# A change to a kernel

A Trainium2 kernel in Tile. Each change is traced through the code before it is run; then its result is given, and at the end why.

## The inputs

From the reference program:

~~~python
D_MODEL = 1024
BATCH = 1
SEQ = 2048
DEPTH = 1
N_META = 16
SSM_WIDTH = D_MODEL // 2
SSM_GROUP = 16
SSM_GROUPS = SSM_WIDTH // SSM_GROUP
SSM_STATE = 64
MLSTM_WIDTH = D_MODEL // 2
MLSTM_HEADS = 4
MLSTM_HEAD_DIM = MLSTM_WIDTH // MLSTM_HEADS
MLSTM_CHUNK = 64
QK_CONV = 4
FFN_DIM = 2816
FFN_CONV = 3
NORM_EPS = 1e-6
PAD_LOG_INPUT_GATE = -1e4
IN_WIDTHS = (SSM_WIDTH, MLSTM_WIDTH, MLSTM_WIDTH, MLSTM_WIDTH, MLSTM_WIDTH, MLSTM_HEADS, MLSTM_HEADS, D_MODEL, D_MODEL)
IN_SPLITS = tuple(int(s) for s in np.cumsum(IN_WIDTHS)[:-1])
N_IN = int(sum(IN_WIDTHS))
kernel_name = 'hybrid_s5_mlstm_gated_trunk'
~~~

The reference program's inputs, by name, type and shape:

~~~text
x: float32 [1, 2048, 1024]
meta_tokens: float32 [16, 1024]
g_mix_pre: float32 [1, 1024]
g_mix_post: float32 [1, 1024]
w_in: float32 [1, 1024, 4616]
b_gates: float32 [1, 8]
ssm_lambda_re: float32 [1, 32, 64]
ssm_lambda_im: float32 [1, 32, 64]
ssm_b_re: float32 [1, 32, 64, 16]
ssm_b_im: float32 [1, 32, 64, 16]
ssm_c_re: float32 [1, 32, 16, 64]
ssm_c_im: float32 [1, 32, 16, 64]
ssm_d: float32 [1, 32, 16]
ssm_log_dt: float32 [1, 32]
w_ssm_glu: float32 [1, 512, 512]
w_qk_conv: float32 [1, 4, 1024]
b_qk_conv: float32 [1, 1024]
g_head_norm: float32 [1, 512]
w_branch_ssm: float32 [1, 512, 1024]
w_branch_mlstm: float32 [1, 512, 1024]
w_out: float32 [1, 1024, 1024]
g_ffn_pre: float32 [1, 1024]
g_ffn_post: float32 [1, 1024]
w_ffn_gate: float32 [1, 1024, 2816]
w_ffn_up: float32 [1, 1024, 2816]
w_ffn_conv: float32 [1, 3, 2816]
b_ffn_conv: float32 [1, 2816]
w_ffn_down: float32 [1, 2816, 1024]
~~~

## The kernel

This version passes the check below. Parts that the changes do not touch are left out, as marked.

~~~python
import math
from contextlib import ExitStack
import concourse.bass as bass
import concourse.tile as tile
from concourse import mybir
from concourse._compat import with_exitstack
from concourse.masks import make_identity
F32 = mybir.dt.float32
F32R = mybir.dt.float32r
I32 = mybir.dt.int32
AF = mybir.ActivationFunctionType
ALU = mybir.AluOpType
# ... lines 13 to 15 left out
NM = 16
D = 1024
KD = 8
FF = 2816
NF = 22
# ... lines 21 to 24 left out
PS_BUFS = {"mm": 2, "ac": 4, "tp": 2}
# ... lines 26 to 29 left out
        self.pl, self.prefix, self.bufs = pl, prefix, bufs
    def tile(self, shape, dt, tag, name):
        return self.pl.tile(shape, dt, tag=self.prefix + tag, name=name, bufs=self.bufs)
def tok_tiles():
    yield 0, 0, NM
    for i in range(16):
        yield i + 1, NM + 128 * i, 128
# ... lines 37 to 46 left out
):
    nc = tc.nc
    S, V, G, P, T = nc.scalar, nc.vector, nc.gpsimd, nc.sync, nc.tensor
    def pool(stack, name, bufs=1, side=None, space=None):
# ... lines 51 to 53 left out
        if space is not None:
# ... lines 55 to 71 left out
    y_d = dp.tile([NF, 128, 2048], F32, name="y_d")
    s_d = dp.tile([8, 4, 128, 11, 128], F32, name="s_d")
    wt_d = dp.tile([2, 4, 128, 11, 256], F32, name="wt_d")
    yo_d = dp.tile([16, 128, 512], F32, name="yo_d")
# ... lines 76 to 84 left out
    S.activation(neghalf[:, 1:2], neghalf[:, 0:1], AF.Copy)
    def bcast_row(dst, src_row):
        P.dma_start(out=dst, in_=src_row.partition_broadcast(dst.shape[0]))
    def rstd_of(pl, ssq, rows, n, scale):
        ms = pl.tile([128, n], F32, tag="ms", name="ms")
        V.tensor_scalar(ms[:rows], ssq[:rows], scale, EPS, ALU.mult, ALU.add)
        rs = pl.tile([128, n], F32, tag="rs", name="rs")
        G.tensor_tensor(rs[:rows], ms[:rows], neghalf[:rows, :n], ALU.pow)
        return rs
# ... lines 94 to 98 left out
        P.dma_start(out=g3, in_=g_ffn_pre)
        P.dma_start(out=cwf, in_=conv_f)
        P.dma_start(out=cbf, in_=b_f)
    def norm_rows(t, pl, t0, rows, post=None):
        xt, hs = t[:, 0:D], t[:, D:2 * D]
        if post is None:
# ... lines 105 to 116 left out
        rs = rstd_of(pl, ssq, rows, 1, 1.0 / D)
        V.tensor_scalar(hs[:rows], xt[:rows], rs[:rows], None, ALU.mult)
    def norm_cols(t, t0, rows):
# ... lines 120 to 122 left out
        for q in range(8 // per):
            tp = pst("tp", [128, per, rows])
            for j in range(per):
                k = q * per + j
                T.transpose(tp[:, j, :], hs[:rows, k * 128:(k + 1) * 128], ident[:rows, :rows])
            ks = slice(q * per, q * per + per)
            V.tensor_tensor(hr[:, ks, :rows], tp, g3[:, ks].unsqueeze(2).to_broadcast([128, per, rows]), ALU.mult)
        P.dma_start(out=h2_d[:, :, t0:t0 + rows], in_=hr[:, :, :rows])
    def split_w(pl, ws, n, scale=1.0):
        wh = pl.tile([128, n], F32R, tag="wh", name="wh")
        wl = pl.tile([128, n], F32R, tag="wl", name="wl")
        S.activation(wh, ws, AF.Copy, scale=scale)
# ... lines 135 to 139 left out
    def load_w(pl, src, n, scale=1.0):
        ws = pl.tile([128, n], F32, tag="ws", name="ws")
        P.dma_start(out=ws, in_=src)
# ... lines 143 to 146 left out
    def mm3(ps, lh, ll, rh, rl, first, last):
        T.matmul(out=ps, lhsT=lh, rhs=rh, start=first, stop=False)
        T.matmul(out=ps, lhsT=lh, rhs=rl, start=False, stop=False)
        T.matmul(out=ps, lhsT=ll, rhs=rh, start=False, stop=last)
    def mm3x(ps, lh, ll, rh, rl, first, last):
        T.matmul(out=ps, lhsT=lh, rhs=rh, start=first, stop=False, skip_group_check=True)
# ... lines 153 to 158 left out
    def pst(tag, shape):
        return psp.tile(shape, F32, tag=tag, name=tag, bufs=PS_BUFS[tag])
# ... lines 161 to 171 left out
    tiles = list(tok_tiles())
    with ExitStack() as phV:
# ... lines 174 to 177 left out
        P.dma_start(out=g1, in_=g_mix_pre)
        vh1 = [dw.tile([128, D], F32R, tag="wh", name="vh1") for _ in range(2)]
        vl1 = [dw.tile([128, D], F32R, tag="wl", name="vl1") for _ in range(2)]
# ... lines 181 to 183 left out
        def split(hi, lo, w):
            S.activation(hi, w, AF.Copy)
            V.tensor_tensor(lo, w, hi.bitcast(F32), ALU.subtract)
        def v_weights(k):
# ... lines 188 to 190 left out
            split(vh0[:, k:k + 2, 8:264], vl0[:, k:k + 2, 8:264], ws[:, :, 0:256])
            v1 = lambda t: t[k // 4].rearrange("p (k n) -> p k n", k=4)[:, k % 4:k % 4 + 2]
            split(v1(vh1), v1(vl1), ws[:, :, 256:512])
        def h_piece(c0, n, k0, nk):
            xs = ap_.tile([128, 576], F32, tag="xs", name="xs", bufs=3)[:, :nk * n].rearrange("p (k c) -> p k c", k=nk)
            P.dma_start(out=xs, in_=h0_t[k0 * 128:(k0 + nk) * 128, c0:c0 + n].rearrange("(k p) c -> p k c", k=nk))
            for i in range(nk):
                k = k0 + i
                dh, dl = hTh[:, k, c0:c0 + n], hTl[:, k, c0:c0 + n]
                S.activation(dh, xs[:, i], AF.Copy, scale=g1[:, k:k + 1])
# ... lines 201 to 209 left out
        def v_tile(i, t0, rows):
            R = slice(0, rows)
            p0 = pst("mm", [128, 264])
            p1 = pst("ac", [128, 256])
# ... lines 214 to 218 left out
            S.activation(ev[R, 0:264], p0[R], AF.Copy, scale=RS[R, i:i + 1])
# ... lines 220 to 225 left out
        P.dma_start(out=wg, in_=w_g.rearrange("(k p) n -> p k n", k=KD))
        split(vh0[:, :, 0:8], vl0[:, :, 0:8], wg)
# ... lines 228 to 233 left out
        for c in range(5):
# ... lines 235 to 238 left out
            while ti < 17 and tiles[ti][1] + tiles[ti][2] <= end:
# ... lines 240 to 243 left out
        tpr = pst("tp", [17, 128])
# ... lines 245 to 247 left out
        P.dma_start(out=rs_d, in_=rsr)
        bcast_row(rb[:, 0:NM], rs_d[0:1, 0:NM])
        P.dma_start(out=rb[:, NM:L], in_=rs_d[1:17, :].rearrange("a t -> (a t)").partition_broadcast(128))
    def v_round(pl, dst, src):
        V.tensor_scalar(dst, src, MAGIC, None, ALU.add)
        V.tensor_scalar(dst, dst, MAGIC, None, ALU.subtract)
    def v_exp(pl, xin, n, pre):
# ... lines 255 to 271 left out
        for src in (n1, nn):
            V.tensor_scalar(src, src, 127.0, 8388608.0, ALU.add, ALU.mult)
            ii = t("ii", I32)
            V.tensor_copy(ii, src)
# ... lines 276 to 304 left out
    def dense_tiles(m, pieces=TN, tags=("mm",)):
        wh, wl = load_w(dw, w_m[m], D)
        for i, (n0, n) in enumerate(pieces):
            ps = pst(tags[i % len(tags)], [128, n])
            for k in range(KD):
                mm3(ps, wh[:, k], wl[:, k], hTh[:, k, n0:n0 + n], hTl[:, k, n0:n0 + n], k == 0, k == KD - 1)
            yield n0, n, ps
    TG = [(NM - 2 + 410 * i, 410) for i in range(5)]
    def dense_gate(m, pl, dst):
        for n0, n, ps in dense_tiles(m, TG):
# ... lines 315 to 317 left out
            P.dma_start(out=dst[:, n0:n0 + n], in_=ev[:, :n])
    def dense_u(m, pl):
        for n0, n, ps in dense_tiles(28 + m, [(344 * i, 344) for i in range(6)], ("ac", "mm")):
            if n0 % 1032 == 0:
                ut = pl.tile([128, 8, 129], F32, tag="ut", name="ut")
            c0 = (n0 % 1032) // 8
            V.tensor_tensor(ut[:, :, c0:c0 + 43], ps.rearrange("p (c j) -> p j c", j=8),
# ... lines 325 to 330 left out
    def ssm(pl):
        def load_blk(blk):
# ... lines 333 to 336 left out
            for dst, src in ((wi, win_d), (tt, tt_d), (w1, wo1_d)):
                P.dma_start(out=dst.rearrange("p g c -> p (g c)"), in_=src[blk])
# ... lines 339 to 343 left out
        for blk in range(8):
            wi, tt, w1, et, ug = nxt
            for g in range(4):
# ... lines 347 to 360 left out
                vp = pst("ac", [128, C8])
                T.matmul(out=vp, lhsT=wi[:, g, :], rhs=ug[:, g, :])
                vs = pl.tile([128, C8], F32, tag="vs", name="vs")
                S.activation(vs[0:64], vp[64:128], AF.Copy)
                S.activation(vs[64:128], vp[0:64], AF.Copy)
# ... lines 366 to 376 left out
                S.activation(xs[0:64, 1:C8], xr[64:128, 0:C8 - 1], AF.Copy)
                S.activation(xs[64:128, 1:C8], xr[0:64, 0:C8 - 1], AF.Copy)
                V.tensor_tensor(xs[:, 1:C8], xs[:, 1:C8], ssf[:, 0:C8 - 1], ALU.mult)
                V.tensor_tensor(xc[:, 1:C8], xc[:, 1:C8], xs[:, 1:C8], ALU.subtract)
                yp = pst("ac", [128, C8])
# ... lines 382 to 384 left out
                S.activation(yo, yp, AF.Copy)
# ... lines 386 to 388 left out
    def dense_qk(m, pl, wt, bt):
        prev = None
        for n0, n, ps in dense_tiles(m):
            buf = pl.tile([128, 3 + 414], F32, tag="buf", name="buf", bufs=3)
            if prev is None:
# ... lines 394 to 406 left out
    def mlstm(pl):
# ... lines 408 to 411 left out
        for c, t0, rows in tok_tiles():
# ... lines 413 to 424 left out
            sp_ = pst("ac", [rows, 4, rows])
# ... lines 426 to 432 left out
            tp = pst("tp", [rows, 4, 128])
            for h in range(4):
                T.transpose(tp[:, h, :], kt[:, h, R], ident)
            kw = pl.tile([128, 4, 128], F32, tag="kw", name="kw")
            V.tensor_tensor(kw[R], tp, colv(W_t)[R].unsqueeze(2).to_broadcast([rows, 4, 128]), ALU.mult)
            if cst is not None:
# ... lines 439 to 443 left out
            dn = pl.tile([128, 4], F32, tag="dn", name="dn")
            junk = pl.tile([128, 128], F32, tag="junk", name="junk")
            tots = []
            for hp_ in range(2):
                tot = pst("ac", [rows, 2, 129])
                for i in range(2):
                    h = hp_ * 2 + i
                    T.matmul(out=tot[:, i, :], lhsT=arg[R, h, R], rhs=vt[R, h, :], start=True, stop=cst is None)
                    if cst is not None:
                        T.matmul(out=tot[:, i, :], lhsT=qs[:, h, R], rhs=cst[:, h, :], start=False, stop=True)
                S.activation(dn[R, hp_ * 2:hp_ * 2 + 2], tot[:, :, 128], AF.Abs)
# ... lines 455 to 457 left out
                tots.append(tot)
            V.tensor_tensor(dn[R], dn[R], colv(EM_t)[R], ALU.max)
            V.reciprocal(dn[R], dn[R])
            ms = pl.tile([128, 4], F32, tag="ms", name="ms")
            V.tensor_tensor(ms[R], dn[R], dn[R], ALU.mult)
            V.tensor_tensor(ms[R], ms[R], ssq[R], ALU.mult)
            V.tensor_scalar(ms[R], ms[R], 1.0 / 128, EPS, ALU.mult, ALU.add)
            rs = pl.tile([128, 4], F32, tag="rs", name="rs")
            G.tensor_tensor(rs[R], ms[R], neghalf[R, 0:4], ALU.pow)
            V.tensor_tensor(rs[R], rs[R], dn[R], ALU.mult)
            yb = pl.tile([128, 512], F32, tag="yb", name="yb")
            for h in range(4):
                V.scalar_tensor_tensor(yb[R, h * 128:(h + 1) * 128], tots[h // 2][:, h % 2, 0:128], rs[R, h:h + 1],
                                       ghb[R, h * 128:(h + 1) * 128], ALU.mult, ALU.mult)
            P.dma_start(out=yb_d[t0:t0 + rows, :], in_=yb[R])
            if c < 16:
                cn = pl.tile([128, 4, 129], F32, tag="cst", name="cst")
                for hp_ in range(2):
                    cp = pst("ac", [128, 2, 129])
# ... lines 477 to 479 left out
                    if cst is None:
# ... lines 481 to 499 left out
    with ExitStack() as phG:
# ... lines 501 to 527 left out
        for r0, c0, c1 in ((128, 1, 17), (NM, 0, 1)):
            V.scalar_tensor_tensor(lf[:r0, :, c0:c1], f3[:r0, :, c0:c1], 0.0, q3[:r0, :, c0:c1], ALU.min,
                                   ALU.subtract)
            V.tensor_copy(li[:r0, :, c0:c1], gb_[:r0, 0:4, c0:c1])
        tpr = pst("tp", [68, 2, 128])
# ... lines 533 to 544 left out
        tpc = pst("tp", [1, 2, 68])
# ... lines 546 to 562 left out
        dm = pst("ac", [128, 2, 68])
# ... lines 564 to 566 left out
        mc = pst("ac", [68, 2])
# ... lines 568 to 577 left out
        P.dma_start(out=nmx_d, in_=nmx)
        em = gw.tile([68, 128], F32, name="em")
        V.tensor_tensor(em, b, mx, ALU.add)
        S.activation(em, em, AF.Exp, scale=-1.0)
        V.tensor_scalar(em, em, QK_GAIN, None, ALU.mult)
        wr = gw.tile([68, 128], F32, name="wr")
        S.activation(wr, A, AF.Exp, bias=nmE)
        tb = pst("tp", [128, 3, 68])
# ... lines 586 to 592 left out
    with ExitStack() as phS:
# ... lines 594 to 597 left out
        P.dma_start(out=lre, in_=lam_re)
        P.dma_start(out=lim, in_=lam_im)
        P.dma_start(out=ldt, in_=log_dt)
# ... lines 601 to 624 left out
        def powers(pl, Xc, Xs, top):
            n = 1
            while n < top:
# ... lines 628 to 662 left out
        den, t1, t2 = t32("den"), t32("t1"), t32("t2")
        V.tensor_tensor(den, lre, lre, ALU.mult)
        V.tensor_tensor(t1, lim, lim, ALU.mult)
        V.tensor_tensor(den, den, t1, ALU.add)
        V.reciprocal(den, den)
        zre, zim = t32("zre"), t32("zim")
        V.tensor_tensor(t1, nr, lre, ALU.mult)
        V.tensor_tensor(t2, abi, lim, ALU.mult)
        V.tensor_tensor(t1, t1, t2, ALU.add)
        V.tensor_tensor(zre, t1, den, ALU.mult)
        V.tensor_tensor(t1, abi, lre, ALU.mult)
        V.tensor_tensor(t2, nr, lim, ALU.mult)
        V.tensor_tensor(t1, t1, t2, ALU.subtract)
        V.tensor_tensor(zim, t1, den, ALU.mult)
# ... lines 677 to 689 left out
        for dst, src in ((Bt, sb), (Bs, sb_sw), (Ct, sc), (Cs, sc_sw)):
            P.dma_start(out=dst, in_=src)
# ... lines 692 to 705 left out
        P.dma_start(out=dcol[112:128, :], in_=ssm_d)
        dd = big("dd", "x2")
        V.tensor_tensor(dd, bc(dcol), ident[:, 112:128].unsqueeze(1).to_broadcast([128, 32, 16]), ALU.mult)
        for blk in range(8):
# ... lines 710 to 715 left out
            def comb(dst, pa, ca, pb, cb, eng):
                tmp = sw.tile(shp, F32, tag="cmb", name="cmb")
                eng.tensor_tensor(dst, pa, ca, ALU.mult)
                eng.tensor_tensor(tmp, pb, cb, ALU.mult)
                eng.tensor_tensor(dst, dst, tmp, ALU.subtract)
# ... lines 721 to 725 left out
            tpw = pst("tp", [128, 4, 128])
            kp = pst("ac", [128, 4, 16])
# ... lines 728 to 732 left out
            S.activation(wi, tpw.rearrange("p g c -> p (g c)"), AF.Copy)
# ... lines 734 to 737 left out
            if blk % 2:
                tps = []
                for hf in range(2):
                    tps.append(pst("ac", [128, 4, 128]))
# ... lines 742 to 745 left out
                for b2 in range(2):
                    ttt = sw.tile([128, 4, 16, 8], F32, tag="ttt", name="ttt")
                    for hf in range(2):
                        S.activation(ttt[:, :, :, hf * 4:hf * 4 + 4],
                                     tps[hf].rearrange("p j (b g h) -> p b g h j", b=2, g=4)[:, b2], AF.Copy)
# ... lines 751 to 762 left out
        P.dma_start(out=wt, in_=conv_qk)
        P.dma_start(out=bt, in_=b_qk)
# ... lines 765 to 770 left out
    def mk_tile(dt=F32):
        return mk.tile([128, 4 * 520], dt, tag="mk", name="mk", bufs=3)
# ... lines 773 to 775 left out
    for b in range(4):
# ... lines 777 to 780 left out
        blkC.append((ts, n, pieces, rowt))
    ya = {}
    def tr4(src, t0, rows):
        yt = cz.tile([128, 520], F32, tag="ya", name="yt", bufs=2)[:, :512]
        P.dma_start(out=yt[:rows], in_=src[t0:t0 + rows, :])
        tp = pst("tp", [128, 4, rows])
        for j in range(4):
            T.transpose(tp[:, j, :], yt[:rows, j * 128:(j + 1) * 128], ident[:rows, :rows])
        return tp
    def front_a(b):
        cs, nc_ = (1, 65) if b == 0 else (2 + 64 * b, 64)
        if b % 2:
            yaT, yah, yal = t4(0).bitcast(F32), t4(1), t4(2)
        else:
            yaT, yah, yal = (mk_tile(d).rearrange("p (m w) -> p m w", m=4) for d in (F32, F32R, F32R))
        w = 8 * nc_
        for m in range(4):
# ... lines 798 to 802 left out
            S.activation(yah[:, m, :w], yaT[:, m, :w], AF.Copy)
# ... lines 804 to 819 left out
    def t4(i):
        return c1.tile([128, 4, 514], F32R, tag=f"t{i}", name=f"t{i}")
    yb2, y2 = {}, {}
    def glu(b):
        ts, n, pieces, rowt = blkC[b]
        yaT, yah, yal = ya[b]
        y2h, y2l = t4(4), t4(5)
        for m in range(4):
# ... lines 828 to 830 left out
            for p0, pn in pieces:
                ps = pst("mm", [128, pn])
# ... lines 833 to 837 left out
                S.activation(y2h[:, m, p0:p0 + pn], tg[:, :pn], AF.Copy)
                V.tensor_tensor(y2l[:, m, p0:p0 + pn], tg[:, :pn], y2h[:, m, p0:p0 + pn].bitcast(F32), ALU.subtract)
        y2[b] = (y2h, y2l)
    def front_b(b):
        ts, n, pieces, rowt = blkC[b]
        ybh, ybl = t4(6), t4(7)
        for c0, rows in rowt:
            cl = slice(c0, c0 + rows)
            ot = cz.tile([128, 4, 128], F32, tag="ot", name="ot", bufs=3)
            P.dma_start(out=ot[:, :, :rows], in_=o_d[:, :, ts + c0:ts + c0 + rows].rearrange("m p t -> p m t"))
            tp = tr4(yb_d, ts + c0, rows)
            V.scalar_tensor_tensor(ot[:, :, :rows], ot[:, :, :rows], 1.0, tp, ALU.add, ALU.mult)
            S.activation(ybh[:, :, cl], ot[:, :, :rows], AF.Copy)
            V.tensor_tensor(ybl[:, :, cl], ot[:, :, :rows], ybh[:, :, cl].bitcast(F32), ALU.subtract)
        yb2[b] = (ybh, ybl)
    mg = {}
    def branches(b):
# ... lines 855 to 857 left out
        mh, ml = [t4(8), t4(9)], [t4(10), t4(11)]
        for m in range(8):
# ... lines 860 to 864 left out
            for p0, pn in pieces:
                pc = slice(p0, p0 + pn)
                pb = pst("mm", [128, pn])
# ... lines 868 to 870 left out
                pa = pst("ac", [128, pn])
# ... lines 872 to 876 left out
                S.activation(mhm, gat[:, 0, pc], AF.Copy)
# ... lines 878 to 881 left out
    def out_proj(b):
# ... lines 883 to 885 left out
        for nh in range(2):
            pss = {}
            for i, (c0, rows) in enumerate(rowt):
                pss[i] = pst("mm" if rows == 2 else "ac", [rows, 512])
            for k in range(KD):
                if k % 2 == 0:
                    ws = dw.tile([128, D], F32, tag="ws", name="ws")
                    P.dma_start(out=ws.rearrange("p (k n) -> p k n", k=2),
                                in_=w_out[k * 128:(k + 2) * 128, nh * 512:(nh + 1) * 512].rearrange(
# ... lines 895 to 897 left out
                for i, (c0, rows) in enumerate(rowt):
                    mm3(pss[i], mh[k // 4][:, k % 4, c0:c0 + rows], ml[k // 4][:, k % 4, c0:c0 + rows], wh, wl,
                        k == 0, k == KD - 1)
            for i, (c0, rows) in enumerate(rowt):
                o = cp.tile([128, 512], F32, tag="o0", name="o0", bufs=OB)
                if b == 3 and nh and i % 2:
                    V.tensor_copy(o[:rows], pss[i])
                else:
                    S.activation(o[:rows], pss[i], AF.Copy)
                os_[i, nh] = o
                if b == 3:
                    P.dma_start(out=o3_d[i * 128:(i + 1) * 128, nh * 512:(nh + 1) * 512], in_=o)
        op[b] = os_
    def out_post(b, i):
        ts, n, pieces, rowt = blkC[b]
        c0, rows = rowt[i]
        o2 = [op[b][i, nh] for nh in range(2)]
        ssq = cp.tile([128, 2], F32, tag="ssq2", name="ssq2", bufs=4)
        for nh in range(2):
            jk = cp.tile([128, 512], F32, tag="jk", name="jk", bufs=2)
            S.activation(jk[:rows], o2[nh][:rows], AF.Square, accum_out=ssq[:rows, nh:nh + 1])
        sq = cp.tile([128, 1], F32, tag="sq", name="sq", bufs=4)
        V.tensor_tensor(sq[:rows], ssq[:rows, 0:1], ssq[:rows, 1:2], ALU.add)
        rs = rstd_of(cp, sq, rows, 1, 1.0 / D)
        src = meta[14:16, :] if rows == 2 else x[ts + c0 - NM:ts + c0 - NM + rows, :]
        for hh in range(2):
            cs_ = slice(hh * 512, hh * 512 + 512)
            xt = cp.tile([128, 512], F32, tag="xh", name="xh", bufs=3)
            P.dma_start(out=xt[:rows], in_=src[:, cs_])
            o = o2[hh]
            V.scalar_tensor_tensor(o[:rows], o[:rows], rs[:rows], g2b[:rows, cs_], ALU.mult, ALU.mult)
            V.tensor_tensor(o[:rows], o[:rows], xt[:rows], ALU.add)
            P.dma_start(out=h1_d[ts + c0:ts + c0 + rows, cs_], in_=o[:rows])
    def norm_block(b, pl):
        for c0, rows in blkC[b][3]:
            t = mk_tile()
            norm_rows(t, pl, blkC[b][0] + c0, rows)
            norm_cols(t, blkC[b][0] + c0, rows)
    WX = (514, 512)
    def op_load(p, hf, half):
        w = WX[p]
        t = mk_tile()[:, 0:4 * w].rearrange("p (k c) -> p k c", k=2)
        ks = slice(4 * half + 2 * hf, 4 * half + 2 * hf + 2)
        if p == 0:
            G.memset(t[:, :, 0:2], 0.0)
            P.dma_start(out=t[:, :, 2:2 * w], in_=h2_d[:, ks, 14:14 + 2 * w - 2])
        else:
            P.dma_start(out=t, in_=h2_d[:, ks, 1040:1040 + 2 * w])
        return t[:, :, 0:w], t[:, :, w:2 * w]
    def op_split(op, p, hf, src):
        hi, lo = (o[:, 2 * hf:2 * hf + 2, 0:WX[p]] for o in op)
        S.activation(hi, src, AF.Copy)
        V.tensor_tensor(lo, src, hi.bitcast(F32), ALU.subtract)
    def ops_first(p):
        op = {n: (t4(2 * i), t4(2 * i + 1)) for i, n in enumerate((1, 6, 2, 7))}
        for hf in range(2):
            b11, b12 = op_load(p, hf, 0)
            op_split(op[1], p, hf, b11)
            b21, b22 = op_load(p, hf, 1)
            V.tensor_tensor(b11, b12, b11, ALU.subtract)
            V.tensor_tensor(b12, b22, b12, ALU.subtract)
            V.tensor_tensor(b22, b22, b11, ALU.subtract)
            op_split(op[6], p, hf, b22)
            op_split(op[2], p, hf, b21)
            op_split(op[7], p, hf, b12)
        return op
    def ops_second(p, op, last):
        op.update({5: (t4(8), t4(9)), 4: (t4(10), t4(11)), 3: last()})
        for hf in range(2):
            b11, b12 = op_load(p, hf, 0)
            b21, b22 = op_load(p, hf, 1)
            V.tensor_tensor(b11, b12, b11, ALU.subtract)
            op_split(op[5], p, hf, b11)
            V.tensor_tensor(b12, b22, b11, ALU.subtract)
            V.tensor_tensor(b21, b21, b12, ALU.subtract)
            op_split(op[4], p, hf, b21)
            op_split(op[3], p, hf, b22)
    def sums_piece(hf):
        t1, t2 = (mk_tile()[:, 0:2048].rearrange("p (k c) -> p k c", k=2) for _ in range(2))
        for t, k0 in ((t1, 2 * hf), (t2, 4 + 2 * hf)):
            P.dma_start(out=t, in_=h2_d[:, k0:k0 + 2, 1040:2064])
        b11, b12, b21, b22 = t1[:, :, 0:512], t1[:, :, 512:1024], t2[:, :, 0:512], t2[:, :, 512:1024]
        V.tensor_tensor(b11, b12, b11, ALU.subtract)
        V.tensor_tensor(b12, b22, b12, ALU.subtract)
# ... lines 982 to 987 stand in the diff
        src = {1: h2_d[:, 0:4, 1040:1552], 2: h2_d[:, 4:8, 1040:1552], 3: h2_d[:, 4:8, 1552:2064],
               5: t13_d[:, :, 0:512], 7: t13_d[:, :, 512:1024], 4: t42_d[:, :, 0:512], 6: t42_d[:, :, 512:1024]}[n]
        t = mk_tile()[:, 0:2048].rearrange("p (k c) -> p k c", k=4)
        P.dma_start(out=t, in_=src)
        op[n] = tiles
        for hf in range(2):
            op_split(op[n], 1, hf, t[:, 2 * hf:2 * hf + 2])
    def down_weight_sums(nh, k):
        kn = min(2, 11 - k)
        t = mk_tile()[:, 0:kn * 1024].rearrange("p (k b n) -> p k b n", k=kn, b=4)
        for h in range(2):
# ... lines 999 to 1019 stand in the diff
    def weight_op(out_, n, pl, tag, src):
        t = pl.tile([128, 2, 512], F32R, tag=tag, name=f"w{n}")
        S.activation(t[:, 0], src, AF.Copy)
        V.tensor_tensor(t[:, 1], src, t[:, 0].bitcast(F32), ALU.subtract)
        out_[n] = t.rearrange("p a (k f) -> p a k f", k=4)
    def weights_first(m, s):
        wg = dw.tile([128, D], F32, tag="ws", name="wg")
        P.dma_start(out=wg, in_=w_gate[m])
        wu = dw.tile([128, D], F32, tag="ws", name="wu")
        P.dma_start(out=wu, in_=w_up[m])
        a11, a12, a21, a22 = wg[:, 0:512], wg[:, 512:D], wu[:, 0:512], wu[:, 512:D]
        out_ = {}
        s1, s2, s3 = s
        weight_op(out_, 1, dw, "wh", a11)
        V.tensor_tensor(s1, a21, a22, ALU.add)
        V.tensor_tensor(s2, s1, a11, ALU.subtract)
        weight_op(out_, 6, dw, "wh", s2)
        weight_op(out_, 2, dw, "wl", a12)
        V.tensor_tensor(s3, a11, a21, ALU.subtract)
        weight_op(out_, 7, dw, "wl", s3)
        return out_, s1, s2, a11, a12, a21, a22
    ffn_constants()
    glu(0)
    front_b(0)
    posts = lambda b: [lambda i=i: out_post(b, i) for i in range(len(blkC[b][3]))]
    for b in range(4):
        done = branches(b)
        if b < 3:
            front_a(b + 1)
            front_b(b + 1)
        else:
            for j in range(2):
                norm_block(j, Small(cr, "n", 2))
        if b:
            with tc.issue_after(done.ins):
                for f in posts(b - 1):
                    f()
        out_proj(b)
        if b < 3:
            glu(b + 1)
    op0 = ops_first(0)
    w0 = weights_first(0, [cz.tile([128, 520], F32, tag="ya", name="s", bufs=2)[:, 0:512] for _ in range(2)]
                       + [cz.tile([128, 512], F32, tag="ot", name="s", bufs=3)])
    phC.close()
    if stop == "C":
        return
    phD = ExitStack()
    hq = pool(phD, "hq", side="right")
    def q4(i):
        return hq.tile([128, 4, 514], F32R, tag=f"q{i}", name=f"q{i}")
    phX = ExitStack()
    du = pool(phX, "du")
    dx = pool(phX, "dx")
    dsm = Small(dx, "n", 2)
    def weights(m):
        return weights_first(m, [du.tile([128, 512], F32, tag=f"s{i}", name=f"s{i}") for i in (1, 2, 3)])
    def weights_second(out_, s1, s2, a11, a12, a21, a22):
        weight_op(out_, 5, dx, "w5", s1)
        weight_op(out_, 4, dx, "w4", a22)
        s4 = du.tile([128, 512], F32, tag="s3", name="s4")
        V.tensor_tensor(s4, a12, s2, ALU.subtract)
        weight_op(out_, 3, dx, "w3", s4)
        return out_
    def ffn_unit(p, m, op, wt, then=None):
        w = WX[p]
        gp_ = du.tile([128, 1028], F32, tag="gp", name="gp")
        if p:
            G.tensor_copy(gp_[:, 2:4], halo[:, m])
        x0 = 0 if p == 0 else 4
        ups = []
        def piece(p0, pn):
            def prod(ps, n, first):
                for k in range(4):
                    mm3x(ps, wt[n][:, 0, k], wt[n][:, 1, k], op[n][0][:, k, p0:p0 + pn], op[n][1][:, k, p0:p0 + pn],
                         first and k == 0, k == 3)
            A, B = pst("ac", [128, pn]), pst("mm", [128, pn])
            u1 = du.tile([128, 512], F32, tag="u1", name="u1", bufs=2)[:, 0:pn]
            u2 = dx.tile([128, 512], F32, tag="u2", name="u2", bufs=2)[:, 0:pn]
            u3 = dx.tile([128, 512], F32, tag="u3", name="u3", bufs=2)[:, 0:pn]
            prod(A, 1, True)
            S.activation(u1, A, AF.Copy)
            yield
            prod(B, 6, True)
            V.tensor_tensor(u2, B, u1, ALU.add)
            yield
            prod(A, 2, False)
            S.activation(gp_[:, x0 + p0:x0 + p0 + pn], A, AF.Copy)
            yield
            prod(B, 7, False)
            V.tensor_tensor(u3, B, u1, ALU.add)
            yield
            C = pst("ac", [128, pn])
            prod(C, 5, True)
            V.tensor_tensor(u3, C, u3, ALU.add)
            yield
            prod(B, 4, False)
            V.tensor_tensor(u1, B, u1, ALU.add)
            yield
            prod(C, 3, False)
            V.tensor_tensor(gp_[:, x0 + w + p0:x0 + w + p0 + pn], C, u2, ALU.add)
            ups.append((x0 + p0 - 4, u1, pn))
            ups.append((x0 + w + p0 - 4, u3, pn))
            yield
        if p == 0:
            for _ in zip(piece(0, 258), piece(258, 256)):
                pass
        else:
            for _ in piece(0, 512):
                pass
        if then:
            then()
        if p == 0:
            G.tensor_copy(halo[:, m], gp_[:, 1026:1028])
        xe = x0 + w - 4
        for o0, o1 in ((0, xe), (xe, 1024)):
            c = dx.tile([128, 514], F32, tag="cc", name="cc", bufs=3)[:, 0:o1 - o0]
            S.activation(c, gp_[:, o0 + 2:o1 + 2], AF.Identity, scale=cwf[:, m, 0:1], bias=cbf[:, m:m + 1])
            for j in (1, 2):
                V.scalar_tensor_tensor(c, gp_[:, o0 + 2 + j:o1 + 2 + j], cwf[:, m, j:j + 1], c, ALU.mult, ALU.add)
            S.activation(c, c, AF.Gelu_apprx_tanh)
            for at, u, pn in ups:
                a, e = max(at, 0), at + pn
                if o0 <= a and e <= o1:
                    V.tensor_tensor(c[:, a - o0:e - o0], c[:, a - o0:e - o0], u[:, a - at:pn], ALU.mult)
            P.dma_start(out=y_d[m, :, p * 1024 + o0:p * 1024 + o1], in_=c)
    s1, s2 = (du.tile([128, 512], F32, tag=f"s{i}", name=f"s{i}") for i in (1, 2))
    V.tensor_tensor(s1, w0[5], w0[6], ALU.add)
    V.tensor_tensor(s2, s1, w0[3], ALU.subtract)
    wt = weights_second(w0[0], s1, s2, *w0[3:])
# ... lines 1149 to 1154 stand in the diff
            op_again(n, op1, (t4(2 * i), t4(2 * i + 1)))
    for m in range(NF):
        if m:
            wt = weights_second(*weights(m))
        if 1 <= m < 9:
            b, c0, rows = late[m - 1]
            if m == 5:
                post = mk_tile()
# ... lines 1163 to 1175 stand in the diff
    op_again(5, op1, (t4(8), t4(9)))
    op_again(4, op1, (t4(10), t4(11)))
    op_again(3, op1, (q4(0), q4(1)))
    ORDER = (1, 6, 2, 7, 5, 4, 3)
    wmain, wrest = {}, {}
    def down_src(nh, n, k0, k1):
        if n in (1, 2, 3):
            r0 = 11 * (n > 1)
            c0 = nh * 512 + 256 * (n == 3)
            return w_down[(r0 + k0) * 128:(r0 + k1) * 128, c0:c0 + 256].rearrange("(k p) n -> p k n", k=k1 - k0)
# ... lines 1186 to 1277 stand in the diff
        V.tensor_tensor(u2, B, u1, ALU.add)
        prod(A, 2, False)
        done(0, 0, A)
        prod(B, 7, False)
        V.tensor_tensor(u3, B, u1, ALU.add)
        C = pst("ac", [128, 256])
        prod(C, 5, True)
        V.tensor_tensor(c[2], C, u3, ALU.add)
        done(1, 1, c[2])
        prod(B, 4, False)
        V.tensor_tensor(c[1], B, u1, ALU.add)
        done(1, 0, c[1])
        if nh:
            finish(tl[1], o[1])
        prod(C, 3, False)
        V.tensor_tensor(c[0], C, u2, ALU.add)
        done(0, 1, c[0])
        if nh:
# ... lines 1296 to 1342 stand in the diff
    import numpy as np
    a = {k: np.asarray(v) for k, v in i.items()}
    w = a["w_in"][0]
    kt = lambda m: np.ascontiguousarray(m.reshape(8, 128, -1).transpose(1, 0, 2))
    def stat(mat, k):
        n = mat.shape[1] // 128
        return mat.reshape(k, 128, n, 128).transpose(2, 1, 0, 3).reshape(n, 128, k * 128)
    u, q, kk, v, o = (w[:, j * 512:(j + 1) * 512] for j in range(5))
    gates, ga, gb = w[:, 2560:2568], w[:, 2568:3592], w[:, 3592:4616]
    rep = lambda p: np.concatenate([p, p], axis=0)
    st = lambda p, s: np.concatenate([p, s], axis=0)
    bre, bim = (a[n][0].transpose(1, 0, 2) for n in ("ssm_b_re", "ssm_b_im"))
    cre, cim = (a[n][0].transpose(2, 0, 1) for n in ("ssm_c_re", "ssm_c_im"))
    row = lambda n: a[n].reshape(1, -1)
    conv = lambda c, n: c.reshape(c.shape[0], n, 128).transpose(2, 1, 0)
    return {
        "x": a["x"][0],
        "meta": a["meta_tokens"],
        "h0_t": np.concatenate([a["meta_tokens"], a["x"][0]], axis=0).T,
        "g_mix_pre": a["g_mix_pre"].reshape(8, 128).T,
        "g_mix_post": row("g_mix_post"),
        "w_v": v,
        "w_g": gates,
        "w_m": stat(np.concatenate([q, kk, o, ga, gb, u], axis=1), 8),
        "b_gates": row("b_gates"),
        "lam_re": rep(a["ssm_lambda_re"][0].T),
        "lam_im": rep(a["ssm_lambda_im"][0].T),
        "log_dt": np.repeat(a["ssm_log_dt"], 128, axis=0),
        "sb": st(bre, bim),
        "sb_sw": st(bim, bre),
        "sc": st(cre, cim),
        "sc_sw": st(cim, cre),
        "ssm_d": a["ssm_d"][0].T,
        "w_glu": stat(a["w_ssm_glu"][0], 4).reshape(2, 2, 128, 512).transpose(0, 2, 1, 3).reshape(2, 128, 1024),
        "conv_qk": conv(a["w_qk_conv"][0], 8),
        "b_qk": a["b_qk_conv"].reshape(8, 128).T,
        "g_head": row("g_head_norm"),
        "w_ba": np.concatenate([stat(a["w_branch_mlstm"][0], 4), stat(a["w_branch_ssm"][0], 4)], axis=2),
        "w_out": a["w_out"][0],
        "g_ffn_pre": a["g_ffn_pre"].reshape(8, 128).T,
        "g_ffn_post": row("g_ffn_post"),
        "w_gate": stat(a["w_ffn_gate"][0], 8),
        "w_up": stat(a["w_ffn_up"][0], 8),
        "conv_f": conv(a["w_ffn_conv"][0], NF),
        "b_f": a["b_ffn_conv"].reshape(NF, 128).T,
        "w_down": a["w_ffn_down"][0],
    }
def kernel(**inputs):
    import numpy as _np
    import concourse.bacc as _bacc
    import concourse.tile as _tile
    from concourse import mybir as _mybir
    from concourse.bass_utils import run_bass_kernel_spmd as _run
    nc = _bacc.Bacc("TRN2", target_bir_lowering=False, num_devices=1)
    arrays, args = {}, []
    for name, a in layouts(inputs).items():
        a = _np.ascontiguousarray(a)
        arrays[f"in_{name}_dram"] = a
        args.append(nc.dram_tensor(f"in_{name}_dram", a.shape, _mybir.dt.from_np(a.dtype), kind="ExternalInput").ap())
    args.append(nc.dram_tensor("out_0_dram", (2048, 1024), _mybir.dt.float32, kind="ExternalOutput").ap())
    with _tile.TileContext(nc, schedule_with_timeline_sim=True) as tc:
        mixer_ffn_kernel(tc, *args)
    r = _run(nc, [arrays], core_ids=[0])
    return r.results[0]["out_0_dram"].reshape(1, 2048, 1024)
~~~

## The check

Each version is built for the chip and then run in the instruction-level simulator with its race detector on. The run must end, and the outputs must be finite and agree with the reference within bounds. A version can fail by a data race, a semaphore race, a deadlock, NaN or inf, wrong values, a read of memory that it has not written, or a refusal by the build. The simulator fills memory that was never written with NaN and refuses most reads of bytes that still belong to an earlier tile. Tile gives a tile its slot at its first write; tiles of one tag take their slots in the order in which the code first writes them, while other ready work may be reordered; a deadlock over slots is found when the kernel is built. The race detector takes semaphore waits and drains, with what follows from them, as order. Queue order serves between TensorE's matmuls and transposes, except in the row-tile case below; on another engine it does not order a compute instruction's write after an earlier compute instruction's read, whatever the distance. It also counts as data races, when nothing orders them, two engines on one PSUM bank and 32-partition quadrant, reads included; two matmuls from different row tiles of one tiling mode into one bank and quadrant; and two Pool instructions in which different Q7 cores both read or both write the same 16 partitions, the cores being counted from each operand's start partition. A wait on an engine's compute instruction covers its earlier compute instructions. Most reads of SBUF or PSUM bytes last written under another tensor's name are refused, padding included.

## Change 1, to the kernel above

~~~diff
--- before.py
+++ after.py
@@ -982,6 +982,7 @@
         yield
         V.tensor_tensor(b22, b22, b11, ALU.subtract)
         V.tensor_tensor(b21, b21, b22, ALU.subtract)
+        yield
         for t, d in ((t1, t13_d), (t2, t42_d)):
             P.dma_start(out=d[:, 2 * hf:2 * hf + 2, :], in_=t)
     def op_again(n, op, tiles):
@@ -999,21 +1000,26 @@
             r0 = (k + 11 * h) * 128
             P.dma_start(out=t[:, :, 2 * h:2 * h + 2].rearrange("p k b n -> p k (b n)"),
                         in_=w_down[r0:r0 + kn * 128, nh * 512:(nh + 1) * 512].rearrange("(k p) n -> p k n", k=kn))
+        yield
         b11, b12, b21, b22 = (t[:, :, b] for b in range(4))
         V.tensor_tensor(b11, b12, b11, ALU.subtract)
         V.tensor_tensor(b12, b22, b12, ALU.subtract)
         V.tensor_tensor(b22, b22, b11, ALU.subtract)
         V.tensor_tensor(b21, b21, b22, ALU.subtract)
+        yield
         for b in range(4):
             P.dma_start(out=wt_d[nh, b, :, k:k + kn, :], in_=t[:, :, b])
-    def down_input_sums(p, m, t1, t2):
-        for h, t in ((0, t1), (1, t2)):
-            P.dma_start(out=t, in_=y_d[m + 11 * h, :, p * 1024:(p + 1) * 1024])
-        a11, a21, a12, a22 = t1[:, 0:512], t1[:, 512:1024], t2[:, 0:512], t2[:, 512:1024]
+    def down_input_sums(p, m):
+        t = mk_tile()[:, 0:2048]
+        for h in range(2):
+            P.dma_start(out=t[:, h * 1024:h * 1024 + 1024], in_=y_d[m + 11 * h, :, p * 1024:(p + 1) * 1024])
+        yield
+        a11, a21, a12, a22 = (t[:, i * 512:i * 512 + 512] for i in range(4))
         V.tensor_tensor(a22, a21, a22, ALU.add)
         V.tensor_tensor(a21, a11, a21, ALU.subtract)
         V.tensor_tensor(a11, a22, a11, ALU.subtract)
         V.tensor_tensor(a12, a12, a11, ALU.subtract)
+        yield
         for i, a in enumerate((a11, a21, a12, a22)):
             P.dma_start(out=s_d[p * 4:p * 4 + 4, i, :, m, :].rearrange("j p t -> p j t"),
                         in_=a.rearrange("p (j t) -> p j t", j=4))
@@ -1149,6 +1155,16 @@
     ops_second(0, op0, lambda: (q4(0), q4(1)))
     late = [(2, c0, rows) for c0, rows in blkC[2][3]] + [(3, c0, rows) for c0, rows in blkC[3][3]]
     sums, post, nxt, op1 = None, None, [], {}
+    wsum, piece_at = list(range(12)), [None]
+    def piece_turn(new):
+        if piece_at[0]:
+            next(piece_at[0], None)
+        piece_at[0] = new
+        if new:
+            next(new)
+    def piece_sums():
+        if piece_at[0]:
+            next(piece_at[0])
     def turn():
         nxt.append(weights(0))
         for i, n in enumerate((1, 6, 2, 7)):
@@ -1163,13 +1179,16 @@
                 bcast_row(post[:, 0:D], g_mix_post)
             t = mk_tile()
             norm_rows(t, dsm, blkC[b][0] + c0, rows, post)
-        elif 10 <= m < 18 and m % 2 == 0:
-            if m % 4 == 2:
-                sums = sums_piece((m - 10) // 4)
-            next(sums, None)
-        if 9 <= m < 21:
-            down_weight_sums((m - 9) // 6, (m - 9) % 6 * 2)
+        elif 9 <= m < 15:
+            if sums:
+                next(sums, None)
+            if m in (9, 12):
+                sums = sums_piece(m // 12)
+                next(sums)
+        w_piece = wsum.pop(0) if 1 <= m < 5 or 14 <= m < 22 else None
+        piece_turn(None if w_piece is None else down_weight_sums(w_piece // 6, w_piece % 6 * 2))
         ffn_unit(0, m, op0, wt, turn if m == NF - 1 else None)
+        piece_sums()
         if 1 <= m < 9:
             norm_cols(t, blkC[b][0] + c0, rows)
     wt = weights_second(*nxt[0])
@@ -1186,92 +1205,116 @@
         return wt_d[nh, {5: 0, 7: 1, 4: 2, 6: 3}[n], :, k0:k1, :]
     def places(n):
         i = ORDER.index(n)
-        wmain[n] = (t4(2 * i), t4(2 * i + 1)) if i < 6 else (q4(0), q4(1))
-    def main_split(n, k0, src):
-        hi, lo = (t[:, k0 // 2:k0 // 2 + 2, 0:512] for t in wmain[n])
-        S.activation(hi, src, AF.Copy)
-        V.tensor_tensor(lo, src, hi.bitcast(F32), ALU.subtract)
+        pair = (t4(2 * i), t4(2 * i + 1)) if i < 6 else (q4(0), q4(1))
+        wmain[n] = [t.rearrange("p a b -> p (a b)")[:, 0:2048] for t in pair]
+    def split(hi, lo, raw):
+        S.activation(hi, raw, AF.Copy)
+        V.tensor_tensor(lo, raw, hi.bitcast(F32), ALU.subtract)
+    def main_split(n, h, raw):
+        split(*(t[:, h * 1024:h * 1024 + 1024] for t in wmain[n]), raw)
     def turn_down():
-        for n in ORDER[:5]:
+        for n in ORDER[:6]:
             t = mk_tile()[:, 0:2048]
             P.dma_start(out=t.rearrange("p (k n) -> p k n", k=8), in_=down_src(0, n, 0, 8))
             places(n)
-            for k in (0, 4):
-                main_split(n, k, t[:, k * 256:k * 256 + 1024].rearrange("p (a n) -> p a n", a=2))
+            for h in range(2):
+                main_split(n, h, t[:, h * 1024:h * 1024 + 1024])
     for m in range(NF):
         if m:
             wt = weights_second(*weights(m))
-        i = m - 1 if m < 12 else m - 13
-        if i >= 0 and i < (11 if m < 12 else 9):
-            t = mk_tile()
-            down_input_sums(int(m > 12), i, t[:, 0:1024], t[:, 1024:2048])
+        i = m - 1 if m < 12 else m - 12
+        piece_turn(down_input_sums(int(m >= 12), i) if m else None)
         ffn_unit(1, m, op1, wt, turn_down if m == NF - 1 else None)
+        piece_sums()
+    piece_turn(None)
     phX.close()
     phM.close()
     phW.close()
     if stop == "D":
         return
     dn = pool(ctx, "dn")
+    PR = [(nh, j, n) for nh in range(2) for j in range(8) for n in ORDER]
+    raw_of, st_of = {}, {}
     def raw_tile():
-        return dn.tile([128, 1408], F32, tag="raw", name="raw", bufs=2)
-    turn_ = [0]
-    def stationary(j, n):
-        raw = raw_tile()
-        src3 = raw.rearrange("p (m t) -> p m t", m=11)
+        return dn.tile([128, 1408], F32, tag="raw", name="raw", bufs=3)
+    def st_load(i):
+        if i >= len(PR):
+            return
+        nh, j, n = PR[i]
+        raw_of[i] = raw_tile()
+        dst = raw_of[i].rearrange("p (m t) -> p m t", m=11)
         if n in (1, 2, 4):
             c0 = j // 4 * 1024 + j % 4 * 128 + 512 * (n == 4)
             m0 = 11 * (n != 1)
-            P.dma_start(out=src3, in_=y_d[m0:m0 + 11, :, c0:c0 + 128].rearrange("m p t -> p m t"))
+            P.dma_start(out=dst, in_=y_d[m0:m0 + 11, :, c0:c0 + 128].rearrange("m p t -> p m t"))
         else:
-            P.dma_start(out=src3, in_=s_d[j, {6: 0, 7: 1, 3: 2, 5: 3}[n]])
+            P.dma_start(out=dst, in_=s_d[j, {6: 0, 7: 1, 3: 2, 5: 3}[n]])
+    turn_ = [0]
+    def st_split(i):
+        if i >= len(PR):
+            return
         turn_[0] += 1
         st = dn.tile([128, 2, 1408], F32R, tag=f"st{turn_[0] % 2}", name="st")
-        S.activation(st[:, 0], raw, AF.Copy)
-        V.tensor_tensor(st[:, 1], raw, st[:, 0].bitcast(F32), ALU.subtract)
-        return st.rearrange("p a (m t) -> p a m t", m=11)
-    def rest_tile(n):
-        wrest[n] = dn.tile([128, 2, 768], F32R, tag=f"x{n}", name=f"x{n}")
-    def rest_split(nh, n):
+        split(st[:, 0], st[:, 1], raw_of.pop(i))
+        st_of[i] = st.rearrange("p a (m t) -> p a m t", m=11)
+    def main_piece(nh, n, h):
+        raw = raw_tile()[:, 0:1024]
+        P.dma_start(out=raw.rearrange("p (k n) -> p k n", k=4), in_=down_src(nh, n, 4 * h, 4 * h + 4))
+        if h == 0:
+            places(n)
+        main_split(n, h, raw)
+    def rest_piece(nh, n):
         raw = raw_tile()[:, 0:768]
         P.dma_start(out=raw.rearrange("p (k n) -> p k n", k=3), in_=down_src(nh, n, 8, 11))
-        rest_tile(n)
-        S.activation(wrest[n][:, 0], raw, AF.Copy)
-        V.tensor_tensor(wrest[n][:, 1], raw, wrest[n][:, 0].bitcast(F32), ALU.subtract)
-    def main_piece(nh, n, k0):
-        raw = raw_tile()[:, 0:1024]
-        P.dma_start(out=raw.rearrange("p (k n) -> p k n", k=4), in_=down_src(nh, n, k0, k0 + 4))
-        if k0 == 0:
-            places(n)
-        main_split(n, k0, raw.rearrange("p (a n) -> p a n", a=2))
+        wrest[n] = dn.tile([128, 2, 768], F32R, tag=f"x{n}", name=f"x{n}")
+        split(wrest[n][:, 0], wrest[n][:, 1], raw)
+    def last_sums():
+        t1, t2 = (raw_tile()[:, 0:1024] for _ in range(2))
+        for h, t in ((0, t1), (1, t2)):
+            P.dma_start(out=t, in_=y_d[10 + 11 * h, :, 1024:2048])
+        a11, a21, a12, a22 = t1[:, 0:512], t1[:, 512:1024], t2[:, 0:512], t2[:, 512:1024]
+        V.tensor_tensor(a22, a21, a22, ALU.add)
+        V.tensor_tensor(a21, a11, a21, ALU.subtract)
+        V.tensor_tensor(a11, a22, a11, ALU.subtract)
+        V.tensor_tensor(a12, a12, a11, ALU.subtract)
+        for i, a in enumerate((a11, a21, a12, a22)):
+            P.dma_start(out=s_d[4:8, i, :, 10, :].rearrange("j p t -> p j t"),
+                        in_=a.rearrange("p (j t) -> p j t", j=4))
     def moving(n, part, k):
         if k < 8:
-            return wmain[n][part][:, k // 2, k % 2 * 256:k % 2 * 256 + 256]
+            return wmain[n][part][:, k * 256:k * 256 + 256]
         return wrest[n][:, part, (k - 8) * 256:(k - 7) * 256]
     def half_gains(nh):
         g = dn.tile([128, 512], F32, tag="g4", name="g4")
         bcast_row(g, g_ffn_post[:, nh * 512:(nh + 1) * 512])
         return g
     sq4 = {}
-    def down_unit(nh, j, g4, before):
+    later = []
+    def down_unit(nh, j, g4):
         tl = (j // 4 * 8 + j % 4, j // 4 * 8 + j % 4 + 4)
-        o = [dn.tile([128, 512], F32, tag="o", name="o", bufs=3) for _ in range(2)]
+        o = [dn.tile([128, 512], F32, tag="o", name="o", bufs=3) for _ in range(2)][::-1]
         if nh == 0:
             for t in tl:
                 sq4[t] = dn.tile([128, 4], F32, tag=f"sq{t}", name="sq4")
         def prod(ps, n, first):
-            for f in before.get(n, ()):
+            i = PR.index((nh, j, n))
+            st_load(i + 3)
+            for f in before(i):
                 f()
-            st = stationary(j, n)
+            st_split(i + 1)
+            st = st_of.pop(i)
             for k in range(11):
                 mm3x(ps, st[:, 0, k], st[:, 1, k], moving(n, 0, k), moving(n, 1, k), first and k == 0, k == 10)
+            if n in (1, 3):
+                while later:
+                    later.pop(0)()
         def done(row, col, src):
             dst = o[row][:, col * 256:col * 256 + 256]
-            jk = dn.tile([128, 256], F32, tag="jk", name="jk")
+            jk = pst("tp", [128, 256])
             S.activation(jk, src, AF.Square, accum_out=sq4[tl[row]][:, nh * 2 + col:nh * 2 + col + 1])
             V.tensor_tensor(dst, src, g4[:, col * 256:col * 256 + 256], ALU.mult)
         A, B = pst("ac", [128, 256]), pst("mm", [128, 256])
-        u1, u2, u3 = (dn.tile([128, 256], F32, tag=f"u{i}", name=f"u{i}") for i in (1, 2, 3))
-        c = [o[0][:, 256:512], o[1][:, 0:256], o[1][:, 256:512]]
+        c = u2, u1, u3 = [o[0][:, 256:512], o[1][:, 0:256], o[1][:, 256:512]]
         prod(A, 1, True)
         S.activation(u1, A, AF.Copy)
         prod(B, 6, True)
@@ -1296,47 +1339,49 @@
             finish(tl[0], o[0])
         else:
             for t, ot in zip(tl, o):
-                P.dma_start(out=yo_d[t], in_=ot)
+                later.append(lambda t=t, ot=ot: P.dma_start(out=yo_d[t], in_=ot))
     def finish(t, o1):
         sm = dn.tile([128, 1], F32, tag="sm", name="sm", bufs=2)
         V.tensor_reduce(out=sm, in_=sq4[t], op=ALU.add, axis=mybir.AxisListType.X)
         rs = rstd_of(Small(dn, "r", 2), sm, 128, 1, 1.0 / D)
-        o0 = dn.tile([128, 512], F32, tag="o", name="o0", bufs=3)
-        P.dma_start(out=o0, in_=yo_d[t])
-        for hh, src in ((0, o0), (1, o1)):
+        y0 = dn.tile([128, 512], F32, tag="y0", name="y0")
+        P.dma_start(out=y0, in_=yo_d[t])
+        for hh, src in ((1, o1), (0, y0)):
             cs_ = slice(hh * 512, hh * 512 + 512)
-            ht = dn.tile([128, 512], F32, tag="ht", name="ht", bufs=2)
+            ht = dn.tile([128, 512], F32, tag="ht", name="ht")
             P.dma_start(out=ht, in_=h1_d[NM + t * 128:NM + (t + 1) * 128, cs_])
-            V.scalar_tensor_tensor(ht, src, rs, ht, ALU.mult, ALU.add)
-            P.dma_start(out=out[t * 128:(t + 1) * 128, cs_], in_=ht)
-    ORDER_ALL = ORDER
-    def late_main(n):
-        for k0 in (0, 4):
-            main_piece(0, n, k0)
-    first = {n: [lambda n=n: rest_split(0, n)] for n in ORDER}
-    for n in ORDER[5:]:
-        first[n].insert(0, lambda n=n: late_main(n))
-    def late_sums(m):
-        down_input_sums(1, m, raw_tile()[:, 0:1024], raw_tile()[:, 0:1024])
-    def second(n):
-        return [lambda: main_piece(1, n, 0), lambda: main_piece(1, n, 4), lambda: rest_split(1, n)]
-    todo = [f for n in ORDER for f in second(n)]
-    cut = [0, 0, 1, 3, 5, 6, 8, 9, 12, 14, 16, 18, 20, 21]
-    for j in range(8):
-        if j == 0:
-            g4 = half_gains(0)
-            before = first
-        elif j == 7:
-            before = {n: todo[cut[i - 1] if i else 0:cut[i]] for i, n in enumerate(ORDER)}
-        else:
-            before = {}
-        down_unit(0, j, g4, before)
-        if j in (1, 2):
-            late_sums(8 + j)
-    g4 = half_gains(1)
-    for j in range(8):
-        before = {n: todo[cut[6 + i]:cut[7 + i]] for i, n in enumerate(ORDER)} if j == 0 else {}
-        down_unit(1, j, g4, before)
+            V.scalar_tensor_tensor(src, src, rs, ht, ALU.mult, ALU.add)
+            later.append(lambda cs_=cs_, src=src: P.dma_start(out=out[t * 128:(t + 1) * 128, cs_], in_=src))
+    first_i, last_i = PR.index((0, 7, 1)), PR.index((1, 0, 1))
+    def before(i):
+        nh, j, n = PR[i]
+        f = []
+        if i < 6:
+            q = ORDER[i + 1]
+            f = [lambda: rest_piece(0, q)]
+            if i in (3, 4):
+                f.append(lambda: main_piece(0, 3, i - 3))
+        elif i in (9, ):
+            f = [last_sums]
+        elif first_i < i < last_i + 7:
+            f = second[cut[i - first_i - 1]:cut[i - first_i]]
+        return f
+    second = [f for n in ORDER for f in (lambda n=n: main_piece(1, n, 0), lambda n=n: main_piece(1, n, 1),
+                                         lambda n=n: rest_piece(1, n))]
+    cut = [0, 0, 2, 3, 5, 6, 8, 9, 12, 14, 16, 18, 21, 21]
+    st_load(0)
+    st_split(0)
+    st_load(1)
+    st_load(2)
+    rest_piece(0, 1)
+    g4 = half_gains(0)
+    for nh in range(2):
+        if nh:
+            g4 = half_gains(1)
+        for j in range(8):
+            down_unit(nh, j, g4)
+    while later:
+        later.pop(0)()
     phD.close()
     phH.close()
 def layouts(i):
~~~

### Trace

1. Inventory, in diff order.
- `sums_piece`: a yield before its stores to `t13_d`, `t42_d`.
- `down_weight_sums`, `down_input_sums`: become three-stage generators; the latter takes one `mk` tile.
- FFN pass 0: `wsum`, `piece_turn`, `piece_sums`; sums at m 9..14, weight pieces at m 1..4 and 14..21.
- `places`, `main_split`, `turn_down`: flat 2048 columns, six products instead of five.
- FFN pass 1: input sums at every m from 1.
- Down phase: `raw` bufs 3, loads three ahead, splits one ahead; `last_sums`; new `before` and `cut`.
- `down_unit`: `u1..u3` alias `o`, `jk` moves to PSUM tag `tp`, stores deferred in `later`.
- `finish`: tag `y0`, one `ht`, in-place result.

2. Generators. Does a bare `next` raise? Each of the two rewritten functions yields twice: `piece_turn` runs the loads, `piece_sums` the arithmetic, and the next `piece_turn` the stores with default None. `piece_sums` thus always meets the second yield. The last pass 0 piece is stored at pass 1 m=0 by `piece_turn(None)`, and the last input piece by the final `piece_turn(None)`, before `phM.close()`.

3. Trip counts. `wsum` has 12 entries; m 1..4 takes 4 and 14..21 takes 8. Sums: m=9 creates piece 0 (9//12), m=10 finishes the arithmetic, m=11 stores; m=12 creates piece 1, m=13 and m=14 finish it. The last norm_cols for `late` is at m=8, so `h2_d` columns 1040:2064 are written before m=9. `turn` at m=21 reads `t13_d`, `t42_d` after m=14.

4. `mk` slots, bufs 3. At m=5 the old weight tile, `post` and `t` are live: three, and the weight tile's stores follow in `piece_turn(None)`. At m=14 the sums pair is stored before the new piece loads. Can `turn` or `turn_down` starve with a piece tile held? That piece's arithmetic depends only on its own loads, which are already traced, so its slot comes free without anything from `turn_down`. No cycle.

5. Input sums. m=1..11 gives i=0..10 for p=0. m=12..21 gives i=0..9 for p=1; i=9 reads `y_d[9]` and `y_d[20]`, the latter written at m=20. Row 10 of p=1 is left to `last_sums`, which reads `y_d[10]`, `y_d[21]` and writes `s_d[4:8, i, :, 10, :]`. It runs at i=9; j=4 starts at entry 28, loaded at 25. The views a11, a21, a12, a22 have the same order as the old pair of tiles.

6. Layout of `wmain`. t4 is [128,4,514], flattened to 2056 columns, of which 2048 are used; half h covers k=4h..4h+3, and `moving` reads `k * 256`. Writer and reader agree. `turn_down` now overwrites t4(10), t4(11), holding op1[4]; `prod(B, 4, False)` of the last unit is traced before `then()`. Product 3 gets its halves at i=3 and i=4, before use at i=6. Its q4 tiles held op1[3], already consumed.

7. Raw ring. Initially: load 0, split 0, loads 1 and 2, rest for n=1. At entry i, load i+3 makes i+1, i+2, i+3 live; a further `raw` from `before(i)` needs the slot of i+1, whose split is traced after it. Is this a slot deadlock? `st_split(i + 1)` needs only raw i+1 and the `st` tile of i-1, freed by prod(i-1), whose operands came earlier. It is ready work and may move ahead. A second piece in the same `before` reuses the slot the first freed by its own split.

8. `last_sums` holds two at once. At i=9 raws 10, 11, 12 are live. t1 takes the slot of 10 after split 10; t2 takes that of 11 after split 11, which needs only prod(9) to free its `st`. prod(9) does not depend on `last_sums`. Load 13 is later in the tag order, but nothing for split 11 needs it. The chain is acyclic.

9. `cut` by hand: first_i=49, last_i=56, i=50..62, indices 0..13 of 14 entries. i=51 loads main 1 (last used at 49); 52 rest 1; 53 main 6 (used at 50); 54 rest 6; 55 main 2; 56 rest 2; 57 all of n=7, needed at 59; 58 main 5; 59 rest 5 and main 4 half 0; 60 the rest of 4, needed at 61; 61 all of n=3, needed at 62. Every product is complete one entry before use and replaced after its last old use.

10. Aliasing. u2=o[0][:,256:512], u1=o[1][:,0:256], u3=o[1][:,256:512]. u3 becomes c[2] after its last use as an addend; u1 becomes c[1] at `V.tensor_tensor(c[1], B, u1, ALU.add)`, its last use; u2 becomes c[0] likewise. `done` squares src before scaling it in place; Tile tracks that write after read. The first `o` written is o[1], by the activation; the reversed list matches, with bufs 3.

11. `later`. nh=0 stores are popped in the next unit's n=1, before that unit's second `o` tile is needed. nh=1: finish(tl[1]) is popped at n=3 and finish(tl[0]) at the next n=1, so the single `y0` is freed before its next load. The `yo_d` stores of (0,7) are popped at (1,0,1), before any finish reads `yo_d`. The drain loop empties the last. `t` is a parameter of `finish`, so the lambda binds the right row.

12. `jk` in PSUM: fp32, ScalarE, [128,256]; the Trainium skill's PSUM page allows 4-byte ScalarE writes. Tag `tp` has its own two banks and nothing reads `jk`. Square of A and the following VectorE read of A share a bank, so they must not overlap; Tile serializes same-bank pairs of two engines, as that page requires.

13. Space in the down phase, bytes per partition. t4: 12×8224=98688; q4: 16448; st 22528; x 43008; raw 16896; o 6144; g4, y0, ht 2048 each. Sum 209856, plus small statistics tiles and constants, against the about 208 KiB that the Trainium skill's SBUF page gives as usable. The old version: 209856-16896-4096+11264+4096+1024+3072=208320, so growth is 1536. About 3,000 bytes remain for `ident` (512), 16 `sq` tiles, `cwf` and the like; visible ones come to roughly 2 KiB. The whole constant pool is left out, so the total cannot be closed; the printed part fits.

14. Weighing. Slot order, indices and values close. The riskiest new access is `last_sums` taking two raw slots while three prefetches are live, closed by `st_split(i + 1)` not depending on it. The remaining doubt is the narrow SBUF margin. The forecast is a pass.

Verdict before the run: it passes the check (chance of passing: 77 in 100).

### Result

The version passed the check. It also gave the right result on a Trainium2 chip.

## Why change 1 passed

A near version produced NaN or inf:

~~~text
NonfiniteError: t42_d_70 has 131072 nan elements, 50%
~~~

From that version to this one:

~~~diff
--- before.py
+++ after.py
@@ -1180,5 +1180,5 @@
             t = mk_tile()
             norm_rows(t, dsm, blkC[b][0] + c0, rows, post)
-        elif 9 <= m < 14:
+        elif 9 <= m < 15:
             if sums:
                 next(sums, None)
~~~

The place most easily broken is the schedule of `sums_piece`. The added `yield` before the stores to `t13_d` and `t42_d` gives each piece three turns: loads with two subtractions, two more subtractions, stores. Piece 0 takes m=9, 10 and 11. Piece 1 is created and stepped at m=12, stepped at m=13, and stores only at m=14. The line that keeps this right is `elif 9 <= m < 15:`, whose m=14 turn gives piece 1 its third step; the first was the bare `next(sums)` at m=12.

The near version differs only in `elif 9 <= m < 14:`. Piece 1 then stops at its second yield, and `d[:, 2 * hf:2 * hf + 2, :]` with hf=1 is never written. In `turn`, n runs 1, 6, 2, 7. The first of these to read a sums tensor is n=6, through `t42_d[:, :, 512:1024]`: 128 × 4 × 512 = 262144 elements, of which planes 2 and 3 are 131072. That is the message's count and its 50%. `t13_d` is missing the same planes, but n=7 reads it later.

The rule comes from the check's text, that unwritten memory holds NaN, and from the code: a generator's tail runs only if it is stepped often enough.

The trace in hindsight. The forecast was right. Step 3 decided it: "m=12 creates piece 1, m=13 and m=14 finish it" is the count that the near version breaks. Step 14 named `last_sums` as the riskiest access instead; the pass settles its slot chain.

Step 9 is loose in "Every product is complete one entry before use": it is true as a lower bound, and exact only for 5, 4 and 3. Product 1 is complete at 52 and used at 56, 6 at 54 for 57, 2 at 56 for 58, 7 at 57 for 59. Those four margins are larger, so the conclusion stands.

Step 13's sums recount to 209856, 208320 and about 3,000, but "roughly 2 KiB" for the rest rested on left-out lines; the build settles that it fits.

To carry over. When a yield is added to a generator that a loop steps, count the steps each instance receives against its yields, and check that the code after the last yield, here the stores, runs before the first reader.
